# A change to a kernel

A Trainium2 kernel in raw Bass. Each change is traced through the code before it is run; then its result is given, and at the end why.

## The inputs

From the reference program:

~~~python
D_MODEL = 2048
BATCH = 1
SEQ = 256
DEPTH = 1
ATTN_WIDTH = D_MODEL // 2
CONV_WIDTH = D_MODEL - ATTN_WIDTH
D_MIX = ATTN_WIDTH + CONV_WIDTH
DIFF_HEAD_DIM = 64
N_DIFF_HEADS = ATTN_WIDTH // (2 * DIFF_HEAD_DIM)
CONV_KERNEL = 31
Q_BLOCK = 128
PEER_HEADS = 8
PEER_KEYS = 128
N_EXPERTS = PEER_KEYS * PEER_KEYS
PEER_TOPK = 16
PEER_KEY_DIM = 256
PEER_TOK_BLOCK = 64
EPS = 1e-6
IN_COLS = 3 * ATTN_WIDTH + 2 * CONV_WIDTH
kernel_name = "hybrid_diffattn_conformer_peer_block"
_drawn_inputs = setup_inputs
def setup_inputs(seed: int = 0) -> dict:
    key = jax.random.key(seed)
    ks = jax.random.split(key, 24)
    D = D_MODEL
    f32 = jnp.float32
    nrm = lambda k, shape, s: jax.random.normal(k, shape, f32) * s
    gain = lambda k, shape: 1.0 + nrm(k, shape, 0.05)
    return {
        "x": nrm(ks[0], (BATCH, SEQ, D), 1.0),
        "c": nrm(ks[1], (BATCH, D), 1.0),
        "w_ada": nrm(ks[2], (DEPTH, D, 6 * D), 0.2 * D ** -0.5),
        "b_ada": nrm(ks[3], (DEPTH, 6 * D), 0.01),
        "g_pre_mix": gain(ks[4], (DEPTH, D)),
        "g_post_mix": gain(ks[5], (DEPTH, D)),
        "g_pre_ffn": gain(ks[6], (DEPTH, D)),
        "g_post_ffn": gain(ks[7], (DEPTH, D)),
        "w_in": nrm(ks[8], (DEPTH, D, IN_COLS), D ** -0.5),
        "lambda_q1": nrm(ks[9], (DEPTH, DIFF_HEAD_DIM), 0.1),
        "lambda_k1": nrm(ks[10], (DEPTH, DIFF_HEAD_DIM), 0.1),
        "lambda_q2": nrm(ks[11], (DEPTH, DIFF_HEAD_DIM), 0.1),
        "lambda_k2": nrm(ks[12], (DEPTH, DIFF_HEAD_DIM), 0.1),
        "g_subln": gain(ks[13], (DEPTH, 2 * DIFF_HEAD_DIM)),
        "conv_w": nrm(ks[14], (DEPTH, CONV_KERNEL, CONV_WIDTH), CONV_KERNEL ** -0.5),
        "conv_b": nrm(ks[15], (DEPTH, CONV_WIDTH), 0.01),
        "conv_ln_g": gain(ks[16], (DEPTH, CONV_WIDTH)),
        "conv_ln_b": nrm(ks[17], (DEPTH, CONV_WIDTH), 0.01),
        "w_out": nrm(ks[18], (DEPTH, D_MIX, D), D_MIX ** -0.5),
        "peer_wq": nrm(ks[19], (DEPTH, D, PEER_HEADS * PEER_KEY_DIM), D ** -0.5),
        "peer_k1": nrm(ks[20], (DEPTH, PEER_KEYS, PEER_KEY_DIM // 2), (PEER_KEY_DIM // 2) ** -0.5),
        "peer_k2": nrm(ks[21], (DEPTH, PEER_KEYS, PEER_KEY_DIM // 2), (PEER_KEY_DIM // 2) ** -0.5),
        "peer_u": nrm(ks[22], (DEPTH, N_EXPERTS, D), D ** -0.5),
        "peer_v": nrm(ks[23], (DEPTH, N_EXPERTS, D), (PEER_HEADS * PEER_TOPK) ** -0.5),
    }
def setup_inputs(seed=0):
    import zlib
    import numpy as np
    out = dict(_drawn_inputs(seed))
    spreads = {}
    factors = {'g_pre_mix': 3.672,
     'g_post_mix': 4.355,
     'g_post_ffn': 8.0,
     'lambda_q1': 8.0,
     'lambda_k1': 8.0,
     'lambda_k2': 31.777,
     'g_subln': 5.113,
     'conv_b': 8.0,
     'conv_ln_g': 5.733,
     'conv_ln_b': 8.0,
     'lambda_q2': 2.778}
    for name, (base, spread) in spreads.items():
        noise = np.random.default_rng([zlib.crc32(name.encode()), seed]).standard_normal(out[name].shape)
        drawn = base * np.exp(spread * noise) if base else spread * noise
        out[name] = __import__('jax').numpy.asarray(drawn.astype(out[name].dtype))
    for name, factor in factors.items():
        out[name] = (out[name] * factor).astype(out[name].dtype)
    return out
~~~

## The kernel

This version passes the check below. Parts that the changes do not touch are left out, as marked.

~~~python
from contextlib import ExitStack
import math
import concourse.bass as bass
from concourse import mybir
P = 128
D = 2048
T = 256
TD = 192
TS = T - TD
SLICES = P // TS
KC = D // P
HEADS = 8
# ... lines 13 to 17 left out
KEYS = 128
# ... lines 19 to 25 left out
RING = 8
UNIT = 1024
UCH = UNIT // P
# ... lines 29 to 32 left out
EXPERT_BLOCKS = KEYS
def at(i, step, first):
    return first if i is None else i * step + first
class Phase:
    def __init__(self, before, n, per, plain=()):
        self.n, self.per, self.plain = n, per, plain
        self.s = before.s_end if before else 0
        self.s_end = self.s + n * per
        self.block, self.blocks = self.s // 2, per // 2
        self.splits = per - len(plain)
        self.h = before.h_end if before else 0
        self.h_end = self.h + n * self.splits
        assert self.splits % 2 == 0
    def nth(self, j):
        return self.h + sum(k not in self.plain for k in range(j))
    def count(self, j, i, back=0):
        return at(i, self.splits, self.nth(j) + 1 - back)
# ... lines 50 to 56 stand in the diff
A_AT = [n for n, kind in enumerate(LOADS) if kind == "a"]
W_AT = [n for n, kind in enumerate(LOADS) if kind == "w"]
W_QKV, W_OUT = KC, KC + 6 * PAIRS
A_GATE, A_FFN = 2 * KC, 3 * KC
GATE_AT = [7, 7] + [min(2 * g + 8, g + 22) for g in range(2, KC)]
MIX_FIRST, MIX_SECOND = (0, 1, 4, 5), (2, 3, 6, 7)
B_UP = PH_UP.block
B_END = B_UP + EXPERT_BLOCKS
GROUPS = EXPERT_BLOCKS // 4
# ... lines 66 to 74 stand in the diff
ROW_ROUTE_FIRST = ROW_MID + N_MID * (PH_MID.n - 1)
ROW_ROUTE = ROW_ROUTE_FIRST + N_ROUTE_FIRST
assert ROW_ROUTE + N_ROUTE * (PH_ROUTE.n - 1) == ROWS and N_MID_FIRST % 2 == N_MID % 2 == N_ROUTE_FIRST % 2 == N_ROUTE % 2 == 0
SUMS_FIRST, SUMS_AT = (6, 8, 9, 10, 12, 13, 14, 15), (0, 2, 4, 6, 8, 10, 12, 14)
F32 = mybir.dt.float32
# ... lines 80 to 84 left out
def build_block(nc, x, c, c_row, w_ada, w_gate_f, b_cols, g_cols, rows, w_front, lambdas, g_subln, conv_w,
                conv_vecs, peer_wq, peer_keys, peer_u, u_rows, peer_v, out):
    with ExitStack() as ctx:
        def sb(name, shape, dt=F32):
            return ctx.enter_context(nc.sbuf_tensor(name, shape, dt))
        def sem(name):
            return ctx.enter_context(nc.semaphore(name))
        big = sb("big", [P, KEYS * TD + 3 * D])
        routed = big[:, 0:KEYS * TD]
        routed_v = routed.rearrange("p (i t) -> p i t", t=TD)
        routed_by_token = routed.rearrange("p (i t) -> p t i", t=TD)
# ... lines 96 to 106 left out
        h_full = region(4096, KC, T)
# ... lines 108 to 155 left out
        ix16 = sb("ix16", [P, 2, TOPK], U32)
        pos16 = sb("pos16", [P, 3, TOPK], U32)
        with nc.sbuf_tensor("raw", [P, RING, UNIT], F32) as raw:
            pass
        w_low = sb("w_low", [P, RING, UNIT], F32R)
        with nc.sbuf_tensor("early", [P, 5 * D], F32) as early:
            pass
        a2 = sb("a2", [P, KC * 2 * T], F32R)
# ... lines 164 to 169 stand in the diff
        slots = pairs + [early[:, n * D:(n + 1) * D] for n in range(4)]
        got = [region(24576 + n * D, D) for n in range(2)] + [early[:, 3072 + n * D:3072 + (n + 1) * D] for n in range(2)]
        ones = sb("ones", [P, P])
# ... lines 173 to 182 stand in the diff
        m_ss, m_st = sb("m_ss", [P, 2, 4]), sb("m_st", [P, 2])
        x2_ss, x2_st = sb("x2_ss", [P, 2, 2]), sb("x2_st", [P, 2])
# ... lines 185 to 192 stand in the diff
        dots_now = sb("dots_now", [P, N_ROUTE_FIRST, 2])
        pair = sel_T[:, 0, :]
        low = sb("low", [P, TD], F32R)
        ident_r = sb("ident_r", [P, P], F32R)
        tiny = sb("tiny", [P, 32])
# ... lines 198 to 201 left out
        ps = ctx.enter_context(nc.psum_tensor("ps", [P, 8, 512], F32))
        x_saved = nc.dram_tensor("x_saved", (P, 2 * D), F32, kind="Internal").ap()
        gate_saved = nc.dram_tensor("gate_saved", (1, D), F32, kind="Internal").ap()
        gel_saved = nc.dram_tensor("gel_saved", (GROUPS, P, 4 * TD), F32, kind="Internal").ap()
        landed = [sem(f"landed{j}") for j in range(RING // 2)]
# ... lines 207 to 238 left out
        gate_f_sum, gate_f_made, gate_f_saved, gate_f_back = (sem("gate_f_sum"), sem("gate_f_made"),
                                                              sem("gate_f_saved"), sem("gate_f_back"))
        sc_ready, sc_copied = sem("sc_ready"), sem("sc_copied")
        gate_f_in = (sem("gate_f_in0"), sem("gate_f_in1"))
        gate_in, gate_exp, sel_ready, selT_ready, selT_copied = (sem("gate_in"), sem("gate_exp"),
# ... lines 244 to 249 stand in the diff
        twice_made, h_turned, h_tok_made = sem("twice_made"), sem("h_turned"), sem("h_tok_made")
        expert_made, row_ix_in, row_gate_in = sem("expert_made"), sem("row_ix_in"), sem("row_gate_in")
        row_in = [sem(f"row_in{n}") for n in range(2)]
        v_row_in = [sem(f"v_row_in{n}") for n in range(4)]
        row_used, v_row_used, dots_put, row_gelu, row_act_made = (sem("row_used"), sem("v_row_used"), sem("dots_put"),
# ... lines 255 to 270 left out
        def _(sp):
            def bring(ph, i, w, block0=0, after=None):
                for n in range(ph.blocks):
                    block = ph.block + n
                    if block < RING // 2 and i is None:
                        sp.wait_ge(*consumed(len(LOADS) - SLOTS + block))
                    else:
                        sp.wait_ge(split_used, at(i, ph.per, 2 * block - RING + 2))
                    src = w[block0 + n] if i is None else \
                        w[bass.ds(i * ph.blocks + block0 + n, 1)].rearrange("o p n -> (o p) n")
# ... lines 281 to 293 left out
            def gel_group(g, i):
                src = gel_saved[g] if i is None else gel_saved[bass.ds(i * 2 + g, 1)].rearrange("o p n -> (o p) n")
# ... lines 296 to 309 left out
            def gel_next(j, i):
                if j in (3, 11):
                    g = 1 + j // 8
                    sp.wait_ge(at_made, at(i, 2, g - 1))
# ... lines 314 to 334 left out
            for ph, w, block0 in ((PH_UP, peer_u, 0), (PH_MID, peer_u, EXPERT_BLOCKS // 4),
                                  (PH_ROUTE, peer_u, EXPERT_BLOCKS // 2)):
                bring(ph, None, w, block0, gate_last if ph is PH_UP else None)
# ... lines 338 to 349 left out
        def _(gp):
# ... lines 351 to 355 left out
            gp.iota(iota[:, :], pattern=[[1, P]], base=0, channel_multiplier=0,
                    allow_small_or_imprecise_dtypes=True).then_inc(consts, 1)
            gp.iota(distm[:, 0:128], pattern=[[-1, 128]], base=0, channel_multiplier=1,
                    allow_small_or_imprecise_dtypes=True).then_inc(pool, 1)
            gp.iota(distm[:, 128:384], pattern=[[-1, 256]], base=128, channel_multiplier=1,
# ... lines 361 to 393 left out
        def _(act):
            act.dma_start(cT[:, :], c).then_inc(c_in, 16)
            act.dma_start(b_col[:, :, :], b_cols).then_inc(small_in, 16)
            act.dma_start(g_col[:, :, :], g_cols).then_inc(small_in, 16)
# ... lines 398 to 418 left out
            for k in range(KC):
                act.wait_ge(xn_put, k // 2 + 1)
                act.wait_ge(mod_made, k + 1)
                act.activation(hT[:, k, :], hT[:, k, :], ACT.Identity, bias=modc[:, 0, k:k + 1],
                               scale=modc[:, 1, k:k + 1]).then_inc(h_made_first, 1)
# ... lines 424 to 430 left out
            def put_qk(p, j):
# ... lines 432 to 435 left out
                act.activation(qk[:, QK_BLOCKS * (p % 2) + j, :], ps[:, e % 2, 0:T], ACT.Copy).then_inc(qk_evac, 1)
# ... lines 437 to 450 left out
            def put_aT(h):
# ... lines 452 to 454 left out
                act.activation(aT[:, h % 2, :], ps[:, 6, 0:384], ACT.Copy).then_inc(aT_copied, 1)
            def head_squares(h):
# ... lines 457 to 459 left out
                for qb in range(2):
                    col = 2 * (h % 2) + qb
# ... lines 462 to 472 left out
            def put_y(p):
                act.wait_ge(oT_ready, p + 1)
                act.activation(yT[:, 2 * p:2 * p + 2, :].rearrange("p a b -> p (a b)"), ps[:, 6, :], ACT.Copy,
                               scale=gsub[:, 0:1]).then_inc(y_ready, 1)
# ... lines 477 to 506 left out
            for ch in range(CONV_CHUNKS):
                act.wait_ge(ln_n, 1 + ch // 4)
                act.activation(convT[:, ch, :], convT[:, ch, :], ACT.Silu, bias=conv_v[:, 2, ch:ch + 1],
                               scale=conv_v[:, 1, ch:ch + 1]).then_inc(z_ready, 1)
# ... lines 511 to 515 left out
            def mix_squares(half):
# ... lines 517 to 520 left out
                for k, n in enumerate((2, 3, 0, 1)):
                    col = 2 * half + n % 2
                    if k >= 2:
                        act.wait_ge(mix_gated, 4 * half + k - 1)
                    act.activation(mix_junk[:, n * 512:(n + 1) * 512], ps[:, banks[n], :], ACT.Square,
                                   accum_out=m_ss[:, n // 2, col:col + 1]).then_inc(mix_sq, 1)
            def hi(ph, j, i):
                if j in ph.plain:
                    return
                s, h = ph.s + j, ph.nth(j)
                if j % 2 == 0:
                    act.wait_ge(landed[s // 2 % 4], at(i, 16 * ph.blocks // 4, 16 * (s // 8 + 1)))
                if h >= 2 or i is not None:
                    act.wait_ge(hi_used, ph.count(j, i, 2))
                    act.wait_ge(lo_ready, ph.count(j, i, 2))
                act.activation(w_hi[:, h % 2, :], raw[:, s % RING, :], ACT.Copy).then_inc(hi_ready, 1)
# ... lines 537 to 566 left out
            def high_chunk(k):
                act.wait_ge(turned, k + 1)
                act.activation(h_full[:, k, :], turned_chunk(k), ACT.Identity, bias=modc[:, 2, k:k + 1],
                               scale=modc[:, 3, k:k + 1]).then_inc(h_put, 1)
                act.wait_ge(h_put, k + 1)
                act.activation(a_hi[:, k, :], h_full[:, k, :], ACT.Copy).then_inc(h_hi, 1)
# ... lines 573 to 577 left out
            def put_q(blk):
                bank = (MIX_SECOND + MIX_FIRST)[blk // 2]
                act.activation(qT[:, blk, :], ps[:, bank, (blk % 2) * T:(blk % 2 + 1) * T], ACT.Copy)\
                    .then_inc(gemm_evac, 1)
            def copy_scores(k):
                n = (0, 1, 4, 5, 2, 3, 6, 7)[k]
                act.wait_ge(sc_ready, k + 1)
                act.activation(s_all[:, 2 * n:2 * n + 2, :],
                               ps[:, MIX_SECOND[k % 4], :].rearrange("p (a b) -> p a b", a=2), ACT.Copy)\
                    .then_inc(sc_copied, 1)
            act.activation(ident_r[:, :], ident[:, :], ACT.Copy).then_inc(ident_put, 1)
# ... lines 589 to 601 left out
            def whole(b0, i, per):
                act.wait_ge(split_used, at(i, 2 * per, 2 * b0 + 2))
            def put_low(b0, i, per):
                act.wait_ge(split_used, at(i, 2 * per, 2 * b0 + 2))
                act.activation(low[:, :], ps[:, b0 % 2, TD:2 * TD], ACT.Copy).then_inc(low_put, 1)
            def gelu(b0, i, per):
                b = b0 - B_UP
                act.wait_ge(summed, at(i, per, b + 1))
                if b % 2 == 0 and (b >= 4 or i is not None):
                    act.wait_ge(gel_out[b // 2 % 2], at(i, 4 * per, 16 * (b // 4)))
                act.activation(stage[:, b % 4, :], ps[:, b0 % 2, 0:TD], ACT.Gelu).then_inc(gemm_evac, 1)
            def save_pair(b, i, per):
                act.wait_ge(gemm_evac, at(i, per, B_UP + b + 1))
                half = b // 2 % 2
                cols = slice(half * 2 * TD, (half + 1) * 2 * TD)
                dst = gel_saved[b // 4, :, cols] if i is None else \
                    gel_saved[bass.ds(i * (per // 4) + b // 4, 1), :, cols].rearrange("o p n -> (o p) n")
                act.dma_start(dst, stage[:, 2 * half:2 * half + 2, :].rearrange("p a t -> p (a t)"))\
                    .then_inc(gel_out[half], 16)
            def put_weights(g, i):
# ... lines 622 to 628 stand in the diff
            def up_unit(ph, j, i, first=False):
                hi(ph, j, i)
                m, per = j // 2, ph.blocks
                if j % 2 and not (first and m == 0):
                    put_low(ph.block + m - 1, i, per)
# ... lines 634 to 639 left out
            for j in range(PH_UP.per):
                if j >= 2:
                    up_unit(PH_UP, j, None, first=True)
                if j == 3:
                    for n in range(4, 8):
                        copy_scores(n)
                if j == 6:
# ... lines 647 to 652 stand in the diff
                if j == 14:
                    for g in range(4):
                        act.wait_ge(h_turned, g + 1)
                        act.activation(h_tok[:, g * 512:(g + 1) * 512], ps[:, 4 + g, :], ACT.Copy)\
                            .then_inc(h_tok_made, 1)
# ... lines 658 to 660 left out
            for j in range(PH_MID.per):
                up_unit(PH_MID, j, None)
# ... lines 663 to 667 left out
            with act.Fori(1, PH_MID.n) as i:
                for j in range(PH_MID.per):
                    up_unit(PH_MID, j, i)
            for j in range(PH_ROUTE.per):
                up_unit(PH_ROUTE, j, None)
# ... lines 673 to 675 left out
                if j == 3:
                    act.wait_ge(sel_ready, 1)
                    for n in range(SLICES):
                        heads = slice(n * ROWS // TOPK, (n + 1) * ROWS // TOPK)
                        act.dma_start(row_gate[n * TS:(n + 1) * TS, :].rearrange("p (h k) -> p h k", k=TOPK),
                                      gates[P - TS:P, heads, :]).then_inc(row_gate_in, 16)
# ... lines 682 to 692 stand in the diff
                act.activation(a_down[:, b:b + 4, P:P + TD], routed_v[:, bass.ds(at(i, 8, 4 * g), 4), :], ACT.Copy)\
                    .then_inc(at_hi, 1)
            def down(i, last=False):
                for j in range(PH_DOWN.per):
                    if i is not None or j >= 2:
                        hi(PH_DOWN, j, i)
                    if j % 8 == 5 and not (last and j > 8):
                        g = 1 + j // 8
                        high_group(g, i, at(i, 2, g + 1))
# ... lines 702 to 706 left out
            save_pair(EXPERT_BLOCKS - 1, None, 1)
            act.wait_ge(dots_put, PH_MID.n + PH_ROUTE.n)
# ... lines 709 to 715 left out
            def put_second(b):
                act.wait_ge(split_used, PH_DOWN.s_end - 1 + b // 6)
                act.activation(f_second[:, (b - 4) * 512:(b - 3) * 512], ps[:, b, :], ACT.Copy).then_inc(f_put_act, 1)
# ... lines 719 to 742 left out
        def _(pe):
            def add_low(b, i, per):
                pe.wait_ge(low_put, at(i, per, b - B_UP + 1))
                pe.matmul(ps[:, b % 2, 0:TD], ident_r[:, :], low[:, :], start=False, stop=True,
                          skip_group_check=True).then_inc(summed, 1)
            def product(ph, n, i, ahead=None):
                b = ph.block + n
                if i is None and b < B_UP + 2:
                    pe.wait_ge(gemm_evac, 10 + 2 * (b - B_UP))
                else:
                    pe.wait_ge(gemm_evac, at(i, ph.blocks, b - 1))
                for half in range(2):
                    if half and (b > B_UP or i is not None):
                        add_low(b - 1, i, ph.blocks)
                    if ahead:
# ... lines 758 to 767 stand in the diff
                    for k in range(UCH):
                        kc = half * UCH + k
                        done = pe.matmul(ps[:, b % 2, 0:2 * TD].rearrange("p (m t) -> p m t", m=2),
                                         w_hi[:, ph.nth(j) % 2, k * P:(k + 1) * P], a_pair[:, kc, :, 0:TD], start=kc == 0,
                                         stop=False, skip_group_check=True)
                    done.then_inc(hi_used, 1)
                    pe.wait_ge(lo_ready, ph.count(j, i))
                    for k in range(UCH):
                        kc = half * UCH + k
                        done = pe.matmul(ps[:, b % 2, 0:TD], w_low[:, s % RING, k * P:(k + 1) * P], a_hi[:, kc, 0:TD],
                                         start=False, stop=False, skip_group_check=True)
                    done.then_inc(split_used, 1)
            pe.wait_ge(consts, 6)
            for b in range(8):
                for kc in (2 * b, 2 * b + 1):
                    for tt in range(2):
                        if b == 0:
                            pe.wait_ge(x_diag, tt + 1)
                        done = pe.matmul(ps[:, b, (kc % 2) * T + tt * P:(kc % 2) * T + (tt + 1) * P],
                                         x_tok[:, tt, kc * P:(kc + 1) * P], diag[:, tt, :], start=True, stop=True)
                done.then_inc(xn_ready, 1)
            for k in range(KC):
# ... lines 790 to 792 left out
                for ch in range(CONV_CHUNKS):
                    for b in (ch, 8 + ch):
                        done = pe.matmul(ps[:, b // 2, (b % 2) * T:(b % 2 + 1) * T],
                                         slots[n % SLOTS][:, b * P:(b + 1) * P], hT[:, k, :],
                                         start=k == 0 and b % 2 == 0, stop=k == KC - 1, skip_group_check=True)
# ... lines 798 to 800 left out
            def qk_block(p, j):
# ... lines 802 to 807 left out
                for kc in range(KC):
                    done = pe.matmul(ps[:, e % 2, 0:T], slots[n % SLOTS][:, kc * P:(kc + 1) * P], hT[:, kc, :],
                                     start=kc == 0, stop=kc == KC - 1)
                done.then_inc(w_used, 1)
            def v_half(p, half):
                n = W_AT[W_QKV + 6 * p + 4 + half]
                pe.wait_ge(*arrived(n))
                for k in range(KC // 2):
                    kc = half * (KC // 2) + k
                    for tt in range(2):
                        done = pe.matmul(ps[:, 4, tt * T:(tt + 1) * T], hT[:, kc, tt * P:(tt + 1) * P],
                                         slots[n % SLOTS][:, k * T:(k + 1) * T],
                                         start=kc == 0 and tt == 0, stop=kc == KC - 1, skip_group_check=True)
# ... lines 821 to 855 left out
            def turn_heads(p):
                pe.wait_ge(on_ready, p + 1)
                for col in range(4):
                    done = pe.transpose(ps[:, 6, col * P:(col + 1) * P],
                                        o_n[:, col // 2, (col % 2) * P:(col % 2 + 1) * P], ident[:, :])
# ... lines 861 to 892 left out
            def mix_step(half, j):
                n = W_AT[W_OUT + 8 * half + j]
                pe.wait_ge(*arrived(n))
                for k in range(2):
# ... lines 897 to 901 left out
                    for bank in range(4):
                        tt, cols = bank // 2, k * UNIT + (bank % 2) * 512
                        done = pe.matmul(ps[:, (MIX_FIRST, MIX_SECOND)[half][bank], :],
                                         mixed(place)[:, tt * P:(tt + 1) * P], slots[n % SLOTS][:, cols:cols + 512],
                                         start=place == 0, stop=place == KC - 1, skip_group_check=True)
# ... lines 907 to 943 left out
            def query_blocks(u):
                k, banks = u % KC, (MIX_SECOND, MIX_FIRST)[u // KC]
                def part(blk, w, a, m):
                    return pe.matmul(ps[:, banks[blk // 2], (blk % 2) * T:(blk % 2 + 1) * T],
                                     w[:, blk * P:(blk + 1) * P], a[:, k, :],
                                     start=k == 0 and m == 0 and blk % 2 == 0, stop=k == KC - 1 and m == 2,
                                     skip_group_check=True)
# ... lines 951 to 956 left out
                for blk in range(8):
                    done = part(blk, w_low[:, u % RING], a_hi, 2)
# ... lines 959 to 994 left out
            def ahead_up(u, i):
# ... lines 996 to 1002 left out
                if u == 12:
                    pe.wait_ge(twice_made, 2)
                    for g in range(4):
                        pe.wait_ge(gate_f_made, g + 1)
                        for kc in range(4):
                            done = pe.transpose(ps[:, 4 + g, kc * P:(kc + 1) * P], h_twice[:, 4 * g + kc, :], ident[:, :])
# ... lines 1009 to 1018 left out
                for n in range(PH_UP.blocks):
                    product(PH_UP, n, i)
            for n in range(PH_MID.blocks):
                product(PH_MID, n, None)
            with pe.Fori(1, PH_MID.n) as i:
                for n in range(PH_MID.blocks):
# ... lines 1025 to 1035 stand in the diff
                for n, src in enumerate((idx1, idx2, gates)):
                    flat = src.rearrange("p r k -> p (r k)")
                    for tt in range(2):
                        done = pe.transpose(ps[:, 2 + n // 2, (n % 2) * T + tt * P:(n % 2) * T + (tt + 1) * P],
                                            flat[:, (1 - tt) * P:(2 - tt) * P], ident[:, :])
                done.then_inc(selT_ready, 1)
# ... lines 1042 to 1047 left out
            def ahead_route(u, i):
                for g in range(6):
                    if USE[g] == u:
                        weights(g, i)
            for n in range(PH_ROUTE.blocks):
                product(PH_ROUTE, n, None, ahead=ahead_first)
            with pe.Fori(1, PH_ROUTE.n) as i:
                for n in range(PH_ROUTE.blocks):
                    product(PH_ROUTE, n, i, ahead=ahead_route)
            def down(i):
                for j in range(PH_DOWN.per):
                    blk = j // 2
                    if j % 8 == 0:
                        pe.wait_ge(at_lo, at(i, 2, j // 8 + 1))
                    pe.wait_ge(hi_ready, PH_DOWN.count(j, i))
                    first, low, second = (a_down[:, blk, P:2 * P], a_down[:, blk, 0:P], a_down[:, blk, 2 * P:3 * P])
                    high, lower = w_hi[:, j % 2], w_low[:, j % RING]
                    for m, (tt, a, w) in enumerate(((0, first, high), (0, low, high), (1, second, high),
# ... lines 1066 to 1069 left out
                        for n in range(2):
                            done = pe.matmul(ps[:, 4 * tt + 2 * (j % 2) + n, :], a, w[:, n * 512:(n + 1) * 512],
                                             start=i is None and blk == 0 and m in (0, 2), stop=False,
                                             skip_group_check=True)
# ... lines 1074 to 1082 left out
            for g in range(4):
# ... lines 1084 to 1088 left out
                pe.matmul(ps[:, 4 + g, :], pair[:, 0:P], acc[:, cols], start=True, stop=False, skip_group_check=True)
                pe.matmul(ps[:, 4 + g, :], pair[:, TS:TD], f_second[:, cols], start=False, stop=True,
                          skip_group_check=True).then_inc(f_paired, 1)
        @block.vector
        def _(dve):
            count = [0]
            def link(ins):
                count[0] += 1
                ins.then_inc(vec, 1)
                dve.wait_ge(vec, count[0])
            def bcast_t(v, n=KC):
                return v[:, None, :].to_broadcast([P, n, T])
            def make_masks(g, i):
# ... lines 1102 to 1112 stand in the diff
                where = MASK if i is not None else MASK_FIRST
                if ph is PH_ROUTE and j in where:
                    make_masks(where.index(j), i)
                s, h = ph.s + j, ph.nth(j)
                if j not in ph.plain:
                    dve.wait_ge(hi_ready, ph.count(j, i))
                    dve.tensor_tensor(w_low[:, s % RING, :], raw[:, s % RING, :], w_hi[:, h % 2, :].bitcast(F32),
                                      ALU.subtract).then_inc(lo_ready, 1)
                if ph is PH_MID:
                    dots_at(j, i, DOTS_MID if i is not None else DOTS_MID_FIRST, ROW_MID, N_MID)
                if ph is PH_ROUTE:
                    dots_at(j, i, DOTS_ROUTE if i is not None else DOTS_ROUTE_FIRST, ROW_ROUTE, N_ROUTE)
            def dots_at(j, i, halves, row0, per):
# ... lines 1126 to 1128 left out
                first = (0 if row0 == ROW_MID else ROW_ROUTE_FIRST) if i is None else row0 - per
                buf, cols = (first + n) % 2, slice(half * UNIT, (half + 1) * UNIT)
                if half == 0:
                    dve.wait_ge(row_in[buf], at(i, 16 * per // 2, 16 * ((first + n) // 2 + 1)))
                if n == 0 and half == 0:
                    if i is not None or row0 != ROW_MID:
                        before = PH_MID.n if row0 == ROW_ROUTE else 0
                        dve.wait_ge(dots_put, at(i, 1, before))
                    else:
                        dve.wait_ge(h_tok_made, 4)
                d = dve.tensor_tensor_reduce(got[buf][:, cols], got[buf][:, cols], h_tok[:, cols], 1.0, 0.0, ALU.mult,
# ... lines 1140 to 1142 left out
                if j == halves[-1]:
                    many = len(halves) // 2
                    dve.wait_ge(row_used, at(i, per, first + many))
                    dve.tensor_tensor(dots[:, bass.ds(at(i, per, first), many)], dots_now[:, 0:many, 0],
                                      dots_now[:, 0:many, 1], ALU.add).then_inc(dots_put, 1)
            def gate_f_step(n):
# ... lines 1149 to 1154 left out
                dve.scalar_tensor_tensor(acc_last[:, half], gate_in_ring[:, g % 2, half], cT[:, g:g + 1],
                                         acc_last[:, half], ALU.mult, ALU.add).then_inc(ada_used, 1)
            def column_sum(nth):
                n, group, k = A_AT[nth], (nth // A_FFN) * 2 + nth % 2, (nth % A_FFN) // 2
                dve.wait_ge(*arrived(n))
                dve.tensor_tensor_reduce(slots[n % SLOTS], slots[n % SLOTS], c_all, 1.0, 0.0, ALU.mult, ALU.add,
                                         macc[:, group, k:k + 1]).then_inc(mod_used, 1)
            def gate_step(k):
# ... lines 1163 to 1168 left out
                dve.scalar_tensor_tensor(acc_gate, slots[n % SLOTS], cT[:, k:k + 1], acc_gate, ALU.mult, ALU.add)\
# ... lines 1170 to 1174 left out
            dve.tensor_scalar(x_st[:, :], x_st[:, :], 1.0 / D, EPS, ALU.mult, ALU.add).then_inc(x_var, 1)
            dve.wait_ge(x_root, 2)
            link(dve.reciprocal(x_st[:, :], x_st[:, :]))
            dve.wait_ge(consts, 6)
            for tt in range(2):
                dve.tensor_scalar(diag[:, tt, :], ident[:, :], x_st[:, tt:tt + 1], None, ALU.mult)\
                    .then_inc(x_diag, 1)
            dve.wait_ge(silu_c, 2)
            for k in range(KC):
                column_sum(2 * k)
                column_sum(2 * k + 1)
                if k == 0:
                    dve.wait_ge(small_in, 16 * N_SMALL)
                    for group in (1, 3):
                        link(dve.tensor_scalar(b_col[:, group, :], b_col[:, group, :], 1.0, None, ALU.add))
                if k == KC - 1:
                    for n in range(2):
                        link(dve.tensor_tensor(lam_in[:, 2 * n, :], lam_in[:, 2 * n, :], lam_in[:, 2 * n + 1, :],
                                               ALU.mult))
                        dve.tensor_reduce(lam_sum[:, n:n + 1], lam_in[:, 2 * n, :], AXX, ALU.add).then_inc(lam_dots, 1)
                    dve.tensor_scalar(gsub[:, :], gsub[:, :], 1.0 - LAMBDA_INIT, None, ALU.mult)
                dve.wait_ge(mod_used, 2 * k + 1)
                dve.tensor_scalar(modc[:, 0, k:k + 1], macc[:, 0, k:k + 1], b_col[:, 0, k:k + 1], None, ALU.add)
                dve.wait_ge(mod_used, 2 * k + 2)
                dve.tensor_scalar(modc[:, 1, k:k + 1], macc[:, 1, k:k + 1], b_col[:, 1, k:k + 1],
                                  g_col[:, 0, k:k + 1], ALU.add, ALU.mult).then_inc(mod_made, 1)
            def conv_taps(a, b):
                for step in range(a, b):
                    ch, j = 2 * (step // (2 * TAPS)) + step % 2, step % (2 * TAPS) // 2
                    if j == 0:
                        dve.tensor_scalar(convT[:, ch, :], upad[:, ch, 0:T], conv_wt[:, ch, 0:1],
                                          conv_v[:, 0, ch:ch + 1], ALU.mult, ALU.add).then_inc(tap, 1)
                    else:
                        dve.wait_ge(tap, step - 1)
                        dve.scalar_tensor_tensor(convT[:, ch, :], upad[:, ch, j:j + T], conv_wt[:, ch, j:j + 1],
                                                 convT[:, ch, :], ALU.mult, ALU.add).then_inc(tap, 1)
            s_read_m = (s_first, s_read)
            def head_scores(h):
# ... lines 1213 to 1215 left out
                for m in range(2):
                    dve.scalar_tensor_tensor(probs[:, h % 2, m, :], distm, -SLOPES[h] / SCALE,
                                             ps[:, 2 + m, 0:384], ALU.mult, ALU.add).then_inc(s_read_m[m], 1)
# ... lines 1219 to 1223 left out
                link(done)
                dve.tensor_scalar(mx[h % 2], mx[h % 2], -SCALE, None, ALU.mult).then_inc(neg_max, 1)
            def head_combine(h):
                p, r = probs[:, h % 2], rcp[h % 2]
                dve.wait_ge(exp_done, h + 1)
                link(dve.reciprocal(r, sums[h % 2]))
                link(dve.tensor_scalar(r[:, 2:4], r[:, 2:4], neg_lam, None, ALU.mult))
# ... lines 1231 to 1237 left out
            def heads_variance(p):
                dve.wait_ge(o_ss, 2 * p + 2)
                dve.tensor_scalar(o_st[:, :], o_st[:, :], 1.0 / P, EPS, ALU.mult, ALU.add).then_inc(o_var, 1)
            def heads_scale(p):
                dve.wait_ge(o_root, p + 1)
                dve.reciprocal(o_st[:, :], o_st[:, :]).then_inc(o_rcp, 1)
            for ch in range(CONV_CHUNKS):
                dve.wait_ge(sig_ready, ch + 1)
                dve.tensor_tensor(upad[:, ch, PAD:PAD + T], ps[:, ch // 2, (ch % 2) * T:(ch % 2 + 1) * T],
                                  sig[:, ch, :], ALU.mult).then_inc(glu_ready, 1)
# ... lines 1248 to 1283 left out
            dve.tensor_tensor(convT, convT, bcast_t(stat[:, 0, :], 8), ALU.subtract).then_inc(ln_cent, 1)
# ... lines 1285 to 1294 left out
            for half in range(2):
                chans = convT[:, 4 * half:4 * half + 4, :]
                dve.tensor_tensor(chans, chans, bcast_t(stat[:, 1, :], 4), ALU.mult).then_inc(ln_n, 1)
# ... lines 1298 to 1324 left out
            dve.tensor_tensor(modc[:, 3, :], modc[:, 3, :], g_col[:, 1, :], ALU.mult).then_inc(mod_f, 1)
# ... lines 1326 to 1330 left out
            def variance(st, done):
                dve.tensor_scalar(st, st, 1.0 / D, EPS, ALU.mult, ALU.add).then_inc(done, 1)
# ... lines 1333 to 1338 left out
            def residual(n):
                tt, half = n // 2, slice((n % 2) * UNIT, (n % 2 + 1) * UNIT)
                dve.scalar_tensor_tensor(x_tok[:, tt, half], mg[:, tt, half], m_st[:, tt:tt + 1],
                                         x_tok[:, tt, half], ALU.mult, ALU.add).then_inc(x2_ready, 1)
# ... lines 1343 to 1358 left out
            def low_chunk(k):
                dve.wait_ge(h_put, k + 1)
                dve.wait_ge(h_hi, k + 1)
                dve.tensor_tensor(a_lo[:, k, :], h_full[:, k, :], a_hi[:, k, :].bitcast(F32), ALU.subtract)\
# ... lines 1363 to 1373 left out
            def experts(ph, q, i, base, row0):
                r = at(i, 2, q + row0)
                j0 = q * (ph.per // 2)
                step = [0]
                def chain(ins, before_max=False):
                    step[0] += 1
                    ins.then_inc(vec, 1)
                    dve.wait_ge(vec, at(i, 2 * CHAIN_STEPS, base + q * CHAIN_STEPS + step[0]))
                    if before_max:
                        dve.memset(tiny[:, 7:8], 0.0)
                early = ph is PH_UP and i is None and q == 0
                second = ph is PH_UP and i is None and q == 1
                def lo_first(n):
                    if not early:
                        lo(ph, j0 + n, i)
                if early:
# ... lines 1390 to 1394 left out
                dve.wait_ge(sc_copied, 4 if early else 8)
                chain(dve.tensor_copy(st.rearrange("p a b -> p (a b)"),
                                      s_all[:, bass.ds(r, 1), :].rearrange("p o n -> p (o n)")), True)
# ... lines 1398 to 1414 left out
                chain(dve.tensor_tensor(cand, v16[:, 0, :].unsqueeze(2).to_broadcast([P, TOPK, TOPK]),
                                        v16[:, 1, None, :].to_broadcast([P, TOPK, TOPK]), ALU.add), True)
# ... lines 1417 to 1426 left out
                dve.tensor_scalar(gates[:, bass.ds(r, 1), :].rearrange("p o n -> p (o n)"), top16, top16[:, 0:1],
                                  None, ALU.subtract)
# ... lines 1429 to 1431 left out
                chain(dve.tensor_tensor(picks, pos_f.unsqueeze(3).to_broadcast([P, 2, TOPK, TOPK]),
                                        iota[:, None, None, 0:TOPK].to_broadcast([P, 2, TOPK, TOPK]), ALU.is_equal))
                lo(ph, j0 + 7, i)
                chain(dve.tensor_tensor(picks, picks, ix16f[:, :, None, :].to_broadcast([P, 2, TOPK, TOPK]),
                                        ALU.mult))
                chain(dve.tensor_reduce(idx[:, :, bass.ds(r, 1), :].rearrange("p m o n -> p m (o n)"), picks, AXX,
                                        ALU.add))
                assert step[0] == CHAIN_STEPS
            def gate_row_out():
                dve.wait_ge(gate_f_sum, 1)
                dve.wait_ge(g_row_in, 32)
                for g in range(4):
                    cols = slice(g * 512, (g + 1) * 512)
                    dve.tensor_tensor(gate_row[:, cols], ps[:, 4 + g, :], g_row[:, cols], ALU.mult)\
# ... lines 1446 to 1456 left out
            link(dve.scalar_tensor_tensor(expert_f, idx1[:, 0:PEER_HEADS, :], float(KEYS), idx2[:, 0:PEER_HEADS, :],
                                          ALU.mult, ALU.add))
            dve.tensor_copy(expert_u, expert_f.rearrange("p h k -> p (h k)")).then_inc(expert_made, 1)
            all_experts(PH_MID, PEER_HEADS)
            dve.memset(tiny[:, 6:7], 0.0).then_inc(gate_in, 1)
            for j in range(2):
                lo(PH_ROUTE, j, None)
            dve.wait_ge(gate_exp, 1)
            link(dve.tensor_reduce(gate_sum, gates, AXX, ALU.add))
            link(dve.reciprocal(gate_sum, gate_sum))
            dve.tensor_tensor(gates, gates, gate_sum.unsqueeze(2).to_broadcast([P, 16, TOPK]), ALU.mult)\
                .then_inc(sel_ready, 1)
            for j in range(2, 4):
                lo(PH_ROUTE, j, None)
# ... lines 1471 to 1476 stand in the diff
                for j in range(PH_ROUTE.per):
                    lo(PH_ROUTE, j, i)
            def make_group(g, i, back):
                dve.wait_ge(gel_back[g % 2], back)
                dst = routed_v[:, bass.ds(at(i, 8, 4 * g), 4), :]
                dve.tensor_tensor(dst, dst, gel_in[g % 2], ALU.mult).then_inc(at_made, 1)
            def low_group(g, i):
                dve.wait_ge(at_hi, at(i, 2, g + 1))
                b = 4 * (g % 2)
                blocks = bass.ds(at(i, 8, 4 * g), 4)
                dve.tensor_tensor(a_down[:, b:b + 4, 0:P], routed_v[:, blocks, 0:P],
                                  a_down[:, b:b + 4, P:2 * P].bitcast(F32), ALU.subtract)
                dve.tensor_tensor(a_down[:, b:b + 4, P + TD:2 * TD], routed_v[:, blocks, P:TD],
                                  a_down[:, b:b + 4, 2 * P:P + TD].bitcast(F32), ALU.subtract).then_inc(at_lo, 1)
            def down(i, last=False):
                for j in range(PH_DOWN.per):
                    g = 1 + j // 8
                    if j % 8 == 5 and not (last and j > 8):
                        make_group(g, i, at(i, 16, 16 * (g // 2 + 1)))
                    if j % 8 == 7 and not (last and j > 8):
                        low_group(g, i)
                    if i is not None or j >= 2:
                        lo(PH_DOWN, j, i)
                    sums_at = SUMS_AT if i is not None else SUMS_FIRST
                    if j in sums_at:
                        add_row(sums_at.index(j), i)
            def add_row(m, i):
                n, half, cols = m // 2, m % 2, slice((m % 2) * UNIT, (m % 2 + 1) * UNIT)
                if half == 0:
                    dve.wait_ge(v_row_in[n], at(i, 16, 16))
                if i is None and n == 0:
                    d = dve.tensor_scalar(acc[:, cols], got[n][:, cols], row_act[:, 0:1], None, ALU.mult)
                else:
                    dve.wait_ge(v_row_used, at(i, 4, n))
                    d = dve.scalar_tensor_tensor(acc[:, cols], got[n][:, cols], row_act[:, bass.ds(at(i, 4, n), 1)],
                                                 acc[:, cols], ALU.mult, ALU.add)
# ... lines 1513 to 1518 left out
            dve.memset(pair[:, P:TD], 0.0).then_inc(pair_made, 1)
# ... lines 1520 to 1524 left out
            link(dve.tensor_tensor(row_act[:, :], dots[:, :], row_gate[:, :], ALU.mult))
# ... lines 1526 to 1530 left out
            def f_gate(tt, g):
                cols = slice(g * 512, (g + 1) * 512)
                dve.wait_ge(f_sq, 4 * tt + g + 1)
                dve.tensor_tensor(ff_tok[:, tt, cols], ps[:, 4 * tt + g, :], gate_f[:, cols], ALU.mult)\
# ... lines 1535 to 1541 left out
            def f_variance(tt):
                dve.wait_ge(f_sq, 4 * tt + 4)
                link(dve.tensor_reduce(f_st[:, tt:tt + 1], f_ss[:, tt, :], AXX, ALU.add))
                dve.tensor_scalar(f_st[:, tt:tt + 1], f_st[:, tt:tt + 1], 1.0 / D, EPS, ALU.mult, ALU.add)\
                    .then_inc(f_var, 1)
            def finish_tile(tt):
                dve.wait_ge(f_root, tt + 1)
                link(dve.reciprocal(f_st[:, tt:tt + 1], f_st[:, tt:tt + 1]))
                dve.wait_ge(f_gated, 4 * tt + 4)
                for n in range(2):
                    half = slice(n * UNIT, (n + 1) * UNIT)
                    dve.scalar_tensor_tensor(ff_tok[:, tt, half], ff_tok[:, tt, half], f_st[:, tt:tt + 1],
                                             x_tok[:, tt, half], ALU.mult, ALU.add).then_inc(out_ready, 1)
# ... lines 1555 to 1619 left out
~~~

## The check

Each version is built for the chip and then run in the instruction-level simulator with its race detector on. The run must end, and the outputs must be finite and agree with the reference within bounds. A version can fail by a data race, a semaphore race, a deadlock, NaN or inf, wrong values, a read of memory that it has not written, or a refusal by the build. The simulator fills memory that was never written with NaN and refuses most reads of bytes that still belong to an earlier tile.

## Change 1, to the kernel above

~~~diff
--- before.py
+++ after.py
@@ -50,7 +50,7 @@
 PH_WQ = Phase(None, BLOCKS // 4, 8)
 PH_UP = Phase(PH_WQ, EXPERT_BLOCKS // 32, 16)
 PH_MID = Phase(PH_UP, EXPERT_BLOCKS // 32, 16, plain=(1, 3, 7, 9, 11, 15))
-PH_ROUTE = Phase(PH_MID, EXPERT_BLOCKS // 16, 16)
+PH_ROUTE = Phase(PH_MID, EXPERT_BLOCKS // 16, 16, plain=(1, 5, 9, 13))
 PH_DOWN = Phase(PH_ROUTE, EXPERT_BLOCKS // 8, 16)
 LOADS = "aaw" * KC + "wawwawawwa" * PAIRS + "aaw" * KC
 N_A, N_W = LOADS.count("a"), LOADS.count("w")
@@ -66,9 +66,10 @@
 TOKEN_GROUPS = TD // 4
 ROWS = PEER_HEADS * TOPK // SLICES
 USE_FIRST, MASK_FIRST, PUT_FIRST = (5, 7, 9, 11, 13, 15), (4, 6, 8, 10, 12, 14), (7, 9, 11, 13, 15, 15)
-USE, MASK, PUT = (1, 4, 6, 9, 12, 14), (0, 3, 5, 8, 11, 13), (3, 6, 8, 11, 14, 15)
+USE, MASK, PUT = (2, 4, 6, 10, 12, 14), (1, 3, 5, 9, 11, 13), (4, 6, 8, 12, 14, 15)
 DOTS_MID_FIRST, DOTS_MID = tuple(range(8, 16)), (1, 2, 5, 6, 9, 10, 13, 14)
-DOTS_ROUTE_FIRST = DOTS_ROUTE = (0, 1, 3, 4, 5, 6, 8, 9, 11, 12, 13, 14)
+DOTS_ROUTE_FIRST = (0, 1, 3, 4, 5, 6, 8, 9, 11, 12, 13, 14)
+DOTS_ROUTE = (0, 2, 4, 5, 6, 7, 8, 10, 12, 13, 14, 15)
 N_MID_FIRST, N_MID, N_ROUTE_FIRST, N_ROUTE = (len(h) // 2 for h in (DOTS_MID_FIRST, DOTS_MID, DOTS_ROUTE_FIRST,
                                                                    DOTS_ROUTE))
 ROW_MID = N_MID_FIRST
@@ -164,6 +165,11 @@
         w_hi = sb("w_hi", [P, 2, UNIT], F32R)
         a_pair = a2[:, :].rearrange("p (k m t) -> p k m t", m=2, t=T)
         a_hi, a_lo = a_pair[:, :, 0, :], a_pair[:, :, 1, :]
+        spare = a2[:, :].rearrange("p (q t) -> p q t", t=T)[:, :, TD:T]
+        h_kept = early[:, 0:KC * 2 * T].rearrange("p (q t) -> p q t", t=T)[:, 0:3 * UCH, TD:T]
+        spare_full = early[:, 0:KC * 2 * T].rearrange("p (q t) -> p q t", t=T)[:, 3 * UCH:3 * UCH + 3, TD:T]
+        spare_gate = spare[:, 3 * UCH:3 * UCH + 3, :]
+        masks_low = spare[:, 3 * UCH:3 * UCH + 8, :]
         a_down = a2[:, 0:8 * 2 * TD].rearrange("p (b c) -> p b c", c=2 * TD)
         acc_gate = early[:, 4 * D:5 * D]
         pairs = [raw[:, 2 * n:2 * n + 2, :].rearrange("p a b -> p (a b)") for n in range(RING // 2)]
@@ -173,10 +179,12 @@
         ident = sb("ident", [P, P])
         iota = sb("iota", [P, P])
         cT = sb("cT", [P, KC])
-        b_col = sb("b_col", [P, 4, KC])
-        g_col = sb("g_col", [P, 2, KC])
-        macc = sb("macc", [P, 4, KC])
-        modc = sb("modc", [P, 4, KC])
+        col = sb("col", [P, 14 * KC])
+        b_col = col[:, 0:4 * KC].rearrange("p (a k) -> p a k", k=KC)
+        g_col = col[:, 4 * KC:6 * KC].rearrange("p (a k) -> p a k", k=KC)
+        macc = col[:, 6 * KC:10 * KC].rearrange("p (a k) -> p a k", k=KC)
+        modc = col[:, 10 * KC:14 * KC].rearrange("p (a k) -> p a k", k=KC)
+        gate_ratio = col[:, 0:TD]
         gsub = sb("gsub", [P, 1])
         x_st = sb("x_st", [P, 2])
         o_st = sb("o_st", [P, 4])
@@ -185,8 +193,10 @@
         f_ss, f_st = sb("f_ss", [P, 2, 4]), sb("f_st", [P, 2])
         sel_T = sb("sel_T", [P, 3, TD])
         stage = sb("stage", [P, 4, TD])
-        oh = sb("oh", [P, 8 * P])
-        masks = oh[:, :].rearrange("p (a t k) -> p a t k", a=2, k=P)
+        with nc.sbuf_tensor("oh", [P, 8 * P], F32) as oh:
+            pass
+        oh_r = sb("oh_r", [P, 8 * P], F32R)
+        masks = oh_r[:, :].rearrange("p (a t k) -> p a t k", a=2, k=P)
         gel_in = (oh[:, 0:4 * TD].rearrange("p (a t) -> p a t", t=TD), stage[:, :, :])
         row_ix = sb("row_ix", [P, ROWS], U32)
         row_gate, dots, row_act = sb("row_gate", [P, ROWS]), sb("dots", [P, ROWS]), sb("row_act", [P, ROWS])
@@ -244,6 +254,7 @@
                                                                  sem("sel_ready"), sem("selT_ready"),
                                                                  sem("selT_copied"))
         oh_ready, oh_used, w_evac = sem("oh_ready"), sem("oh_used"), sem("w_evac")
+        oh_low, kept = sem("oh_low"), sem("kept")
         gel_out = (sem("gel_out0"), sem("gel_out1"))
         gel_back = (sem("gel_back0"), sem("gel_back1"))
         at_made = sem("at_made")
@@ -622,7 +633,18 @@
                 act.wait_ge(oh_used, at(i, 6, g + 1))
                 act.activation(routed_by_token[:, bass.ds(at(i, 24, 4 * g), 4), :],
                                ps[:, 2 + g % 6, :].rearrange("p (a b) -> p a b", a=4), ACT.Copy).then_inc(w_evac, 1)
-            def route(j, i, put_at):
+            def low_masks(g, i):
+                act.wait_ge(oh_ready, at(i, 6, g + 1))
+                for t in range(4):
+                    token = bass.ds(at(i, 24, 4 * g + t), 1)
+                    done = act.activation(masks_low[:, 2 * t:2 * t + 2, :],
+                                          masks[:, 1, t, :].bitcast(F32).rearrange("p (a b) -> p a b", b=T - TD),
+                                          ACT.Copy, scale=gate_ratio[:, token])
+                done.then_inc(oh_low, 1)
+            def route(j, i, put_at, mask_at):
+                for g in range(6):
+                    if mask_at[g] + 1 == j:
+                        low_masks(g, i)
                 for g in range(6):
                     if put_at[g] == j:
                         put_weights(g, i)
@@ -647,6 +669,10 @@
                     for n in range(2):
                         act.activation(h_twice[:, :, n * TS:(n + 1) * TS], h_full[:, :, TD:T], ACT.Copy)\
                             .then_inc(twice_made, 1)
+                if j == 9:
+                    act.activation(h_kept.rearrange("p (c s) t -> p c s t", s=3),
+                                   h_full[:, UCH:KC, 0:TD].rearrange("p c (s t) -> p c s t", s=3), ACT.Copy)\
+                        .then_inc(kept, 1)
                 if j == 11:
                     act.wait_ge(gate_f_made, 4)
                     act.dma_start(gate_saved, gate_row[0:1, :]).then_inc(gate_f_saved, 16)
@@ -682,11 +708,11 @@
                     act.wait_ge(x2_saved, 16)
                     act.wait_ge(gate_f_saved, 16)
                     act.wait_ge(row_gate_in, 16 * SLICES)
-                route(j, None, PUT_FIRST)
+                route(j, None, PUT_FIRST, MASK_FIRST)
             with act.Fori(1, PH_ROUTE.n) as i:
                 for j in range(PH_ROUTE.per):
                     up_unit(PH_ROUTE, j, i)
-                    route(j, i, PUT)
+                    route(j, i, PUT, MASK)
             def high_group(g, i, made):
                 act.wait_ge(at_made, made)
                 b = 4 * (g % 2)
@@ -758,10 +784,15 @@
                         ahead(2 * n + half, i)
                     s, j = ph.s + 2 * n + half, 2 * n + half
                     if j in ph.plain:
+                        if ph is PH_ROUTE and i is None:
+                            pe.wait_ge(kept, 1)
                         for k in range(UCH):
-                            kc = half * UCH + k
-                            done = pe.matmul(ps[:, b % 2, 0:TD], raw[:, s % RING, k * P:(k + 1) * P],
-                                             h_full[:, kc, 0:TD], start=False, stop=False, skip_group_check=True)
+                            a = h_full[:, UCH + k, 0:TD].rearrange("p (s t) -> p s t", s=3)
+                            if ph is PH_ROUTE:
+                                a = h_kept[:, 3 * k:3 * k + 3, :]
+                            done = pe.matmul(ps[:, b % 2, 0:TD].rearrange("p (s t) -> p s t", s=3),
+                                             raw[:, s % RING, k * P:(k + 1) * P], a, start=False, stop=False,
+                                             skip_group_check=True)
                         done.then_inc(split_used, 1)
                         continue
                     pe.wait_ge(hi_ready, ph.count(j, i))
@@ -1025,11 +1056,14 @@
                     product(PH_MID, n, i)
             def weights(g, i):
                 pe.wait_ge(oh_ready, at(i, 6, g + 1))
+                pe.wait_ge(oh_low, at(i, 6, g + 1))
                 if i is not None:
                     pe.wait_ge(w_evac, at(i, 6, g - 5))
                 for t in range(4):
-                    done = pe.matmul(ps[:, 2 + g, t * P:(t + 1) * P], masks[:, 1, t, :], masks[:, 0, t, :], start=True,
-                                     stop=True)
+                    where = ps[:, 2 + g, t * P:(t + 1) * P]
+                    pe.matmul(where, masks[:, 0, t, :], masks[:, 1, t, :], start=True, stop=False, skip_group_check=True)
+                    done = pe.matmul(where.rearrange("p (a b) -> p a b", b=T - TD), masks[:, 0, t, :],
+                                     masks_low[:, 2 * t:2 * t + 2, :], start=False, stop=True, skip_group_check=True)
                 done.then_inc(oh_used, 1)
             def turn_choice():
                 pe.wait_ge(sel_ready, 1)
@@ -1102,11 +1136,11 @@
                 if i is not None or g:
                     dve.wait_ge(oh_used, at(i, 6, g))
                 dve.tensor_tensor(masks[:, 0], iota[:, None, :].to_broadcast([P, 4, P]),
-                                  sel_T[:, 0, bass.ds(at(i, 24, 4 * g), 4)].unsqueeze(2).to_broadcast([P, 4, P]),
+                                  sel_T[:, 1, bass.ds(at(i, 24, 4 * g), 4)].unsqueeze(2).to_broadcast([P, 4, P]),
                                   ALU.is_equal)
                 for t in range(4):
                     token = bass.ds(at(i, 24, 4 * g + t), 1)
-                    done = dve.tensor_scalar(masks[:, 1, t, :], iota[:, :], sel_T[:, 1, token], sel_T[:, 2, token],
+                    done = dve.tensor_scalar(masks[:, 1, t, :], iota[:, :], sel_T[:, 0, token], sel_T[:, 2, token],
                                              ALU.is_equal, ALU.mult)
                 done.then_inc(oh_ready, 1)
             def lo(ph, j, i):
@@ -1471,6 +1505,13 @@
             dve.wait_ge(selT_ready, 1)
             dve.tensor_copy(sel_T[:, 0:2, :], ps[:, 2, :].rearrange("p (a b) -> p a b", a=2)[:, :, 0:TD])
             link(dve.tensor_copy(sel_T[:, 2, :], ps[:, 3, 0:TD]))
+            gate = sel_T[:, 2, :].rearrange("p (s t) -> p s t", s=3)
+            ratio = gate_ratio.rearrange("p (s t) -> p s t", s=3)
+            link(dve.tensor_copy(spare_gate, gate))
+            link(dve.tensor_tensor(ratio, gate, spare_full, ALU.subtract))
+            link(dve.tensor_scalar(spare_full, spare_full, 1e-30, None, ALU.max))
+            link(dve.reciprocal(spare_full, spare_full))
+            link(dve.tensor_tensor(ratio, ratio, spare_full, ALU.mult))
             for j in range(4, PH_ROUTE.per):
                 lo(PH_ROUTE, j, None)
             with dve.Fori(1, PH_ROUTE.n) as i:
~~~

### Trace

1. Hunks in order.
- `PH_ROUTE` gets `plain=(1, 5, 9, 13)`: splits 16 to 12, counts on `hi_ready`, `hi_used`, `lo_ready`.
- `USE`, `MASK`, `PUT`, `DOTS_ROUTE` move.
- New views: `spare`, `spare_gate`, `masks_low` on `a2` (F32R); `h_kept`, `spare_full` on `early` (F32).
- `b_col`, `g_col`, `macc`, `modc` become slices of `col`; `gate_ratio = col[:, 0:192]`.
- `oh` is closed at once, `oh_r` (F32R) follows; `masks` on `oh_r`, `gel_in[0]` on `oh`.
- Semaphores `oh_low`, `kept`.
- ACT: `low_masks`, called at `mask_at[g] + 1`; copy into `h_kept` at PH_UP j == 9.
- PE: plain units read `h_kept` in PH_ROUTE; `weights` does two matmuls per token into bank 2+g.
- DVE: `sel_T` rows 0 and 1 swap in `make_masks`; five linked ops form `gate_ratio`.

2. Aliases. `raw` and `early` are closed with `pass` and the next tensor is allocated; `lo` writes `w_low[:, s % RING]` from `raw[:, s % RING]`, which fits `w_low` lying on `raw` and `a2` on `early`. Sizes: `early` 10240 floats, `a2` 16·2·256 = 8192. With q = 2k+m, `spare` row q is columns 192:256 of a 256-wide row. `h_kept` is q 0..23, `spare_gate` and `spare_full` q 24..26 (the same bytes under two names), `masks_low` q 24..31. The split units in `product` read `a_pair[:, kc, :, 0:TD]` only, columns 0:192, disjoint from all of these.

3. Phase counts. PH_UP: n 4, PH_MID: n 4, PH_ROUTE: n 8; blocks 32+32+64 = 128 = `EXPERT_BLOCKS`. Splits 12 is even, so the assert holds. For ROUTE nth offsets: j=0→0, 2→1, 3→2, 4→3, 6→4, 15→11. `w_hi[:, h % 2]` alternates over non-plain units; `count(j, i, 2)` on `hi_used` at j=2 is h+0, the unit two splits back. h_end moves by 8·12 = 96, even, so `w_hi[:, j % 2]` in `down` still equals `nth(j) % 2`. All plain j are odd, so half = 1 and `start=False` follows half 0's `start=kc == 0`; the `landed` wait of the even j reaches PE through `hi_ready`. Consistent.

4. `h_kept` write. ACT writes the columns 192:256 of `a_hi`/`a_lo` rows k 0..11 at PH_UP j == 9. Who last touched them? PE's `query_blocks` read `a[:, k, :]` over all 256 columns; ACT's `hi` at j ≤ 9 waits `hi_used` from PH_UP units, which PE increments after those matmuls, and matmuls complete in program order (the Trainium skill, "PSUM — Partial Sum Buffer"). DVE's `a_lo` write precedes those matmuls. `h_twice` copies from `h_full`, not `a2`. Shapes: out [8,3,64], in `h_full[:, 8:16, 0:192]` as [8,3,64]; row 3k+s holds chunk 8+k, tokens 64s.., matching `h_kept[:, 3k:3k+3]`. PE waits `kept ≥ 1` on trip None. That read is ordered.

5. `low_masks` against `weights`. Trip i, group g: DVE waits `oh_used ≥ 6i+g`, writes masks, increments `oh_ready` to 6i+g+1; ACT waits that value, writes `masks_low`, increments `oh_low`; PE waits both. The previous group's PE read of `masks_low` is before `oh_used`, before DVE, before `oh_ready`, before ACT's rewrite. ACT's read of `masks[:, 1]` is before `oh_low`, before PE's `oh_used`, before DVE's rewrite. Last: i=7, g=5 gives 48 on each. Tokens 24·7+20+3 = 191 < 192. Closed both ways.

6. Deadlock? Steady trip, g=0: DVE masks at j=1 after `lo(0)` (needs `hi_ready` of unit 0); ACT `low_masks` after `up_unit(2)`, where `hi(2)` waits units of the previous trip; PE `weights(0)` at u=2 before its `hi_ready`. g=1: masks at 3, ACT at 4: `hi(4)` waits `hi_used` of unit 2, which PE gives after `weights(0)`; `weights(1)` is at u=4. g=3: masks 9, low 10, use 10: `hi(10)` waits unit 7. `put_low` at odd j waits `split_used` of the previous block; ACT at even j=4 follows `put_low` at 3, needing units 0,1. No cycle. First trip: mask 4, low 5, use 5. ACT `up_unit(5)`: `hi` returns (plain), `put_low` needs units 2,3, and PE at u=5 runs `add_low` then `weights(0)`; ACT supplies both. Mask 6, low 7, use 7: `hi(7)` waits `hi_used` of unit 4, done; DVE's mask 6 needs `oh_used ≥ 1`, given at u=5. Mask 14, low 15, use 15, then `put_weights` 4 and 5 after `low_masks`. No cycle there either. `w_evac ≥ 6i+g-5`: PUT 15 of the previous trip precedes ACT's `low_masks(0)`.

7. PSUM bits in `weights`. Each t: `start=True` clears the bits of bank 2+g, writes columns t·128.., setting them; the second matmul adds there. Earlier t's columns keep data and are complete. Per the same PSUM page, `first_mm` clears bits, not data. Bank 2+g is read by ACT only after `oh_used`.

8. Values. Old: lhsT = (iota==idx2)·gate, rhs = (iota==idx1): out[j, i]. New: lhsT = (iota==`sel_T[1]`=idx2), rhs = (iota==idx1)·gate rounded to F32R: out[j, i] again. Low term: mask_hi·ratio, ratio = (g − g_hi)/max(g_hi, 1e-30), so hi + low = g at the hit. g = 0 gives 0·1e30 = 0, finite. Both matmul operands are F32R; `masks_low` [2,64] matches `where` split by 64.

9. Ratio chain. `tensor_copy(spare_gate, gate)` writes under `a2`; `tensor_tensor(ratio, gate, spare_full)` reads under `early`. Is this a read of bytes held by another tensor? `lo` gives the evidence: slot s is written as `raw` by DMA, read as `raw`, written as `w_low`, read as `w_low` by PE; each read is under the writer's name. The kernel reads rounded data through `a_hi[...].bitcast(F32)` and `w_hi.bitcast(F32)`, never through the other name. In `lo`, `raw` is rewritten by DMA before its next read. Here the last write to q 24..26, columns 192:256, is under `a2`, both from `a_hi`/`a_lo` rows 12, 13 and from `spare_gate`; nothing writes them as `early` between. So the subtraction reads, as `early`, bytes whose last writer is `a2`. The simulator refuses most reads of bytes that still belong to another tile. This read lies on every schedule.

10. The other new reads by name. `h_kept`: written as `early`, read as `early`. `masks_low`: written and read as `a2`, after `spare_full` was rewritten as `early`. `masks`: `oh_r` both ways; `gel_in[0]` is DMA-written as `oh`, then read as `oh`. Sound.

11. Build legality. `tensor_scalar` and `reciprocal` write F32 under `early`, not under `a2`, the tensor through which a matmul later reads those bytes as F32R. `h_kept` F32 beside `raw` F32 in one matmul is one dtype. `scale=gate_ratio[:, token]` is an F32 pointer at a dynamic offset on ACT; whether the builder takes that, the Trainium skill does not say.

12. `gate_ratio` overwrites `col[0:192]`: `b_col`, `g_col`, `macc`, `modc` groups 0 and 1. ACT's reads of `modc[:, 0:2]` end at `h_made_first`, long before; groups 2, 3 (192:224) stay. `spare_full` versus `masks_low`: DVE links precede `oh_ready`. No race.

13. Weighing. Counts, orders and values close. The certain item is step 9: `spare_full` read under `early` right after a write under `a2`, at the start of PH_ROUTE. A build refusal (step 11) would come earlier but is only possible. Forecast: the run stops on that read.

Verdict before the run: it reads memory that it has not written, or goes out of bounds (chance of passing: 30 in 100).

### Result

The version read memory that it had not written, or went out of bounds.

~~~text
RuntimeError: Attempt to read data for sbuf tensor early (id: 11) accessed memory that's potentially conflicting with
  - a2 (line 90, 
~~~

## Why change 1 failed

Another version passed the same check. Against the failing version:

~~~diff
--- before.py
+++ after.py
@@ -1508,8 +1508,8 @@
             gate = sel_T[:, 2, :].rearrange("p (s t) -> p s t", s=3)
             ratio = gate_ratio.rearrange("p (s t) -> p s t", s=3)
             link(dve.tensor_copy(spare_gate, gate))
-            link(dve.tensor_tensor(ratio, gate, spare_full, ALU.subtract))
-            link(dve.tensor_scalar(spare_full, spare_full, 1e-30, None, ALU.max))
+            link(dve.tensor_tensor(ratio, gate, spare_gate.bitcast(F32), ALU.subtract))
+            link(dve.tensor_scalar(spare_full, spare_gate.bitcast(F32), 1e-30, None, ALU.max))
             link(dve.reciprocal(spare_full, spare_full))
             link(dve.tensor_tensor(ratio, ratio, spare_full, ALU.mult))
             for j in range(4, PH_ROUTE.per):
~~~

`link(dve.tensor_copy(spare_gate, gate))` writes rows 24 to 26, columns 192:256, through `spare`, a view of `a2`. The next line, `tensor_tensor(ratio, gate, spare_full, ALU.subtract)`, reads those rows and columns through `spare_full`, a view of `early`. `early` is closed with `pass` just before `a2` is allocated, and the message names the two as overlapping.

The deciding rule is read from the message and from the repair that passed: most reads under one tensor's name, this one among them, are refused while the bytes were last written under another's. The message as printed names no instruction. The subtraction is likely the one, as the first read of `spare_full`; the `ALU.max` line had the same fault behind it.

The repair makes both lines read `spare_gate.bitcast(F32)`, the writer's name. The `ALU.max` line then writes `spare_full` under `early`, so `reciprocal` and the final multiply read what `early` wrote. The `h_kept` reads under `early` stand in both versions, protected by ACT's copy under `early` and `pe.wait_ge(kept, 1)`.

With `a2` starting where `early` did, as the views assume, both names address the same bytes and `link` orders the write before the read. The repair then changes no value, only the checker objects, and a chip would read the same data (not run).

The trace in hindsight. Step 9 decided it: a write under `a2`, then a read under `early`. Step 3 is loose in "h_end moves by 8·12 = 96": `h_end` lies 96 past the phase's `h`, while the change itself moves it by 8·4 = 32, from 128 past `h` to 96. Both are even, so the parity argument holds. The message confirms the overlap of `early` and `a2` that step 2 inferred. The passing version keeps `scale=gate_ratio[:, token]`, so the build doubt of step 11 is settled. Step 4 (the `a_lo` write before `query_blocks`), step 6 (the first trip's uses, made in `ahead_first`), step 9 (`raw` written by DMA) and step 10 (`gel_in[0]` written as `oh`) rested on left-out lines.

To carry over. When a change adds two views of the same SBUF bytes, one on a closed tensor and one on the tensor allocated over it, follow each read back to its last write and check that both use the same tensor. To read F32R data as F32, the kernel's own form is `.bitcast(F32)` on the writer's view.
